# A change to a kernel

A Trainium2 kernel in raw Bass. Each change is traced through the code before it is run; then its result is given, and at the end why.

## The inputs

From the reference program:

~~~python
D_MODEL = 1024
BATCH = 1
SEQ = 1024
DEPTH = 1
CHUNK = 64
Q_BLOCK = 128
NORM_EPS = 1e-6
GDN_HEADS = 4
GDN_HEAD_DIM = 128
GDN_WIDTH = GDN_HEADS * GDN_HEAD_DIM
CONV_WIDTH = 4
MLA_HEADS = 8
MLA_NOPE_DIM = 64
MLA_ROPE_DIM = 32
MLA_V_DIM = 64
MLA_Q_RANK = 256
MLA_KV_RANK = 128
MLA_WIDTH = MLA_HEADS * MLA_V_DIM
ROPE_THETA = 10000.0
MIX_WIDTH = GDN_WIDTH + MLA_WIDTH
D_FF = 4 * D_MODEL
IN_SIZES = (GDN_WIDTH, GDN_WIDTH, GDN_WIDTH, GDN_WIDTH, GDN_HEADS, GDN_HEADS,
            MLA_Q_RANK, MLA_KV_RANK, MLA_ROPE_DIM)
IN_WIDTH = 4 * GDN_WIDTH + 2 * GDN_HEADS + MLA_Q_RANK + MLA_KV_RANK + MLA_ROPE_DIM
CONV_WIDTH_2 = 512
CONV_GROUPS = 8
CONV_TAPS = 3
N_HEADS = 8
HEAD_DIM = 64
ATTN_WIDTH = N_HEADS * HEAD_DIM
D_FF_2 = 4 * D_MODEL
N_MOD = 6
EPS = 1e-6
IN_COLS = 3 * CONV_WIDTH_2 + 3 * ATTN_WIDTH + 2 * D_MODEL
_drawn_inputs = setup_inputs
def setup_inputs(seed=0):
    out = dict(first_inputs(seed))
    for name, value in second_inputs(seed + 1).items():
        if name != "x":
            out[name + "_2"] = value
    return out
def setup_inputs(seed=0):
    import zlib
    import numpy as np
    out = dict(_drawn_inputs(seed))
    spreads = {}
    factors = {'q_norm': 3.555,
     'b_ada_2': 5.437,
     'g_post_mix_2': 4.236,
     'g_pre_mlp_2': 4.196,
     'g_post_mlp_2': 4.137}
    for name, (base, spread) in spreads.items():
        noise = np.random.default_rng([zlib.crc32(name.encode()), seed]).standard_normal(out[name].shape)
        drawn = base * np.exp(spread * noise) if base else spread * noise
        out[name] = __import__('jax').numpy.asarray(drawn.astype(out[name].dtype))
    for name, factor in factors.items():
        out[name] = (out[name] * factor).astype(out[name].dtype)
    return out
~~~

## The kernel

This version passes the check below. Parts that the changes do not touch are left out, as marked.

~~~python
import math
from contextlib import ExitStack
import concourse.bass as bass
import numpy as np
from concourse import mybir
F32 = mybir.dt.float32
F32R = mybir.dt.float32r
I32 = mybir.dt.int32
ALU = mybir.AluOpType
ACT = mybir.ActivationFunctionType
AX_X = mybir.AxisListType.X
P = 128
D = 1024
SEQ = 1024
NT = SEQ // P
KD = D // P
HALF = 512
EPS = 1e-6
D_FF = 4 * D
GDN_HEADS = 4
CHUNK = 64
GDN_W = GDN_HEADS * P
CONV_W = 4
MLA_HEADS = 8
NOPE = 64
ROPE = 32
DQK = NOPE + ROPE
V_DIM = 64
# ... lines 29 to 37 left out
GDN_PANELS = 3 * GDN_HEADS
# ... lines 39 to 43 left out
SB_DIM = 64
# ... lines 45 to 53 left out
SB_PAIRS = SB_HEADS // 2
# ... lines 55 to 87 left out
    tiles = sorted(SB_ORDERS[i][4 * half:4 * half + 4])
# ... lines 89 to 93 left out
GDN_PAIRS = NT // 2
# ... lines 95 to 98 left out
def gdn_half(g):
    return slice(g * CHUNK, (g + 1) * CHUNK)
MLA_PAIRS = MLA_HEADS // 2
# ... lines 102 to 109 stand in the diff
    if half == 0:
        return (MLA_CHUNKS + 2) * i + 13 if i < MLA_PAIRS - 1 else (MLA_CHUNKS + 2) * MLA_PAIRS - 1
    return mla_chunk_count(i + 2, 1) + 1 if i < MLA_PAIRS - 2 else (MLA_CHUNKS + 2) * MLA_PAIRS - (2 if i == MLA_PAIRS - 2 else 0)
# ... lines 113 to 121 left out
C_ID, C_ONES, C_CSUM, C_STRICT, C_CHUNK = 0, 128, 256, 384, 512
LEVELS = (1, 2, 4, 8, 16, 32)
# ... lines 124 to 128 left out
C_SIGN = C_FREQ + 1
C_QUARTER = C_SIGN + 1
C_QUARTER_ANGLE = C_QUARTER + 1
N_CONST = C_QUARTER_ANGLE + 1
V_MIXPRE, V_FFNPRE, V_QN, V_KVN, V_CONV = 0, 8, 16, 18, 19
# ... lines 134 to 136 left out
N_VEC = V_CONV2 + CONV2_TAPS * (CONV2 // P)
N_BADA = N_MOD * KD
N_VEC2 = N_BADA + KD
def constants():
    c = np.zeros((P, N_CONST), np.float32)
    r, k = np.arange(P)[:, None], np.arange(P)[None, :]
    same = r // CHUNK == k // CHUNK
# ... lines 144 to 157 left out
    c[2 * ROPE:P, C_SIGN] = np.tile(np.repeat([-1.0, 1.0], ROPE // 2), 2)
# ... lines 159 to 161 left out
class Ring:
    SLOTS = 4
    def __init__(self, sem, total, raws, his, los, after=None):
        self.raw, self.hi, self.lo = raws, his, los
# ... lines 166 to 168 left out
        self.hi_done, self.split_done, self.used = sem("w_hi_done"), sem("w_split_done"), sem("w_slab_used")
# ... lines 170 to 175 left out
    def credit(self, eng):
        eng.sem_inc(self.split_done, self.SLOTS)
        eng.sem_inc(self.used, self.SLOTS)
    def start(self, sp):
        sp.wait_ge(self.split_done, self.SLOTS + self.base)
    def start_split(self, pool):
        pool.wait_ge(self.used, self.SLOTS + self.base)
# ... lines 183 to 189 left out
    def split(self, pool, n0, trips, j, width=1024):
        r, s = j % self.nraw, j % self.nslab
        pool.wait_ge(self.raw_full[r], trips * 16 + (self.fills[r] * 16 + 16))
        pool.wait_ge(self.used, n0 + (self.SLOTS + self.base + j - self.behind(n0, j, self.first_slab, self.nslab) + 1))
# ... lines 194 to 199 left out
    def ready(self, pe, n0, j):
        pe.wait_ge(self.split_done, n0 + (self.SLOTS + self.base + j + 1))
    def panel_done(self, eng, n0, j):
        eng.wait_ge(self.used, n0 + (self.SLOTS + self.base + j + 1))
class Chain:
    def __init__(self, eng, s):
        self.eng, self.s, self.base, self.n = eng, s, 0, 0
    def link(self, ins):
        ins.then_inc(self.s, 1)
        self.n += 1
        self.eng.wait_ge(self.s, self.base + self.n)
    def loop(self, i, per):
        self.start = self.base + self.n
        self.base, self.n, self.per = self.start + i * per, 0, per
    def end(self, trips):
        assert self.n == self.per, (self.n, self.per)
        self.base, self.n = self.start + trips * self.per, 0
def two_blocks(nc, d, out):
    ctx = ExitStack()
    with ctx:
        sems = {}
        def sem(name):
            if name not in sems:
                sems[name] = ctx.enter_context(nc.semaphore(name))
            return sems[name]
        SB0 = 16512
        def sb(name, kb, shape, dt=F32):
            t = nc.alloc_sbuf_tensor_at(name, list(shape), dt, offset=SB0 + int(kb * 1024))
            return t
        consts = sb("consts", 0, [P, N_CONST])
        vec = sb("vec_cols", 6.75, [P, N_VEC])
# ... lines 231 to 238 left out
        ones = consts[:, C_ONES:C_ONES + P]
# ... lines 240 to 251 left out
        in_hi = sb("in_hi", 57, [P, KD, SEQ], F32R)
        in_lo = sb("in_lo", 89, [P, KD, SEQ], F32R)
        qkv = sb("qkv_feat", 121, [P, GDN_PANELS, SEQ])
# ... lines 255 to 258 left out
        xpad = sb("conv_in", 199.25, [P, SEQ + CONV_W - 1])
        conv_y = sb("conv_y", 49, [P, SEQ])
        conv_t = sb("conv_tanh", 53, [P, SEQ])
        ss_gdn = sb("ss_gdn", 203.5, [P, NT, GDN_PANELS])
# ... lines 263 to 265 left out
        o_f = sb("mla_out_feat", 73, [P, MLA_PAIRS, SEQ])
        cq_f = sb("cq_feat", 89, [P, 2, SEQ])
        ckv_f = sb("ckv_feat", 97, [P, SEQ])
# ... lines 269 to 276 stand in the diff
        wq_rope = sb("wq_rope", 38, [P, 2, P])
        wk = sb("wk_pair", 39, [P, P])
        w_kv = sb("w_kv_all", 45, [P, 1024])
        sm_max, sm_neg, sm_sum, sm_rec = [sb(n, 40 + 0.0625 * x, [P, 2, NT])
                                          for x, n in enumerate(("sm_max", "sm_neg", "sm_sum", "sm_rec"))]
# ... lines 282 to 291 left out
        g_cum, g_rk, g_eps, g_eg, g_cd, g_cv = [g_tok[:, n * NT:(n + 1) * NT, :] for n in range(6)]
        g_arg, g_exp, g_sp, g_la, g_beta, g_tot, g_ekd, g_bk = [
# ... lines 294 to 296 left out
        G_CUM, G_KEY, G_EPS, G_EG, G_CD, G_CV = range(6)
# ... lines 298 to 321 left out
        e_last = sb("exp_g_last", 204.5, [P, NT, 2, GDN_HEADS])
# ... lines 323 to 354 left out
        ps = ctx.enter_context(nc.psum_tensor("ps", [P, 8, HALF], F32))
        R1 = Ring(sem, 8, raws[:3], slab_hi[:3], slab_lo[:3])
        R2 = Ring(sem, GDN_PANELS, raws[:3], slab_hi[:3], slab_lo[:3], R1)
        R3 = Ring(sem, 16, raws, slab_hi, slab_lo, R2)
# ... lines 359 to 403 left out
        def _(sp):
# ... lines 405 to 411 left out
            sp.dma_start(consts[:], d["consts"]).then_inc(sem("consts_in"), 16)
# ... lines 413 to 435 left out
                token_slab(m)
            R2.start(sp)
# ... lines 438 to 448 stand in the diff
                    c, r, x = (2 * i + h) * DQK, h * ROPE, 2 * ROPE + h * ROPE
                    parts = ((wq_nope[:, :, h * NOPE:(h + 1) * NOPE], w_q_up[:, :, c:c + NOPE]),
                             (wq_rope[:, :, r:r + ROPE], w_q_up[:, :, c + NOPE:c + DQK]),
                             (wq_rope[:, :, x:x + half], w_q_up[:, :, c + NOPE + half:c + DQK]),
                             (wq_rope[:, :, x + half:x + ROPE], w_q_up[:, :, c + NOPE:c + NOPE + half]),
                             (wk[:, h * NOPE:(h + 1) * NOPE], d["w_kv_up"][0][:, (2 * i + h) * P:(2 * i + h) * P + NOPE]))
                    for dst, src in parts:
                        sp.dma_start(dst, src).then_inc(sem("mla_w_in"), 16)
# ... lines 457 to 514 left out
        def _(pool):
            R1.credit(pool)
            pool.sem_inc(sem("conv_done"), 1)
            pool.sem_inc(sem("conv_in_done"), 2)
            pool.sem_inc(sem("ss_gdn_done"), 2)
# ... lines 520 to 548 left out
            R2.start_split(pool)
            for j in range(3):
                R2.split(pool, 0, 0, j)
            pool.wait_ge(sem("lat_sq_done"), 2 * NT)
            pool.tensor_scalar(lat_ms[:, 0:NT], lat_ss[:, 0:NT], 1.0 / Q_RANK, EPS, ALU.mult, ALU.add)
            pch.link(pool.tensor_scalar(lat_ms[:, NT:], lat_ss[:, NT:], 1.0 / KV_RANK, EPS, ALU.mult, ALU.add))
            pool.tensor_tensor(lat_rstd[:], lat_ms[:], half_neg[:, 0:2 * NT], ALU.pow).then_inc(sem("lat_rstd_done"), 1)
# ... lines 556 to 562 stand in the diff
                                        ALU.mult, ALU.add))
            expo = half_neg[:, 0:NT * GDN_HEADS].rearrange("p (t h) -> p t h", h=GDN_HEADS)
            pool.tensor_tensor(g_rk[:], g_rk[:], expo, ALU.pow).then_inc(sem("qk_norm_done"), 1)
            def each_block(mask):
                return consts[:, mask:mask + CHUNK].unsqueeze(1).broadcast_to([P, GDN_BLOCKS, CHUNK])
# ... lines 568 to 579 left out
            def gdn_out_rstd(i, a):
                pool.wait_ge(sem("o_ss_done"), 2 * i + a + 2)
                pool.sem_inc(sem("wait_carrier"), 1)
                pool.tensor_tensor(o_ms[:], o_ss[:], g_blk[:, G_EPS, 2 * i + a, :], ALU.add).then_inc(sem("o_ms_done"), 1)
                pool.wait_ge(sem("o_ms_done"), 2 * i + a + 1)
                pool.tensor_tensor(o_rstd[:], o_ms[:], half_neg[:, 0:GDN_HEADS], ALU.pow).then_inc(sem("o_rstd_done"), 1)
            def gdn_pair(i):
                last = i == GDN_PAIRS - 1
# ... lines 588 to 605 left out
            pool.wait_ge(sem("e_last_done"), 2)
# ... lines 607 to 623 left out
            def projection_splits(ring, following, post, pre, first=0):
# ... lines 625 to 641 left out
                for t in range(NT):
                    ins = pool.memset(acc[:, t, :], 0.0)
                ins.then_inc(sem("ffn_acc"), 4)
# ... lines 645 to 680 left out
        def _(pe):
# ... lines 682 to 697 left out
            def panel(hi, lo, a_hi, a_lo, banks, nk, done, halves=(0, 1), ready=None):
                for h in halves:
                    o = ps[:, banks[h], :]
                    cols = slice(h * HALF, (h + 1) * HALF)
                    for k in range(nk):
                        w = slice(k * P, (k + 1) * P)
                        if ready:
                            ready(k)
                        pe.matmul(o, hi[:, w], a_hi[:, k, cols], start=(k == 0), stop=False)
                        pe.matmul(o, hi[:, w], a_lo[:, k, cols], start=False, stop=False)
                        mm = pe.matmul(o, lo[:, w], a_hi[:, k, cols], start=False, stop=(k == nk - 1))
                    if done[h]:
                        mm.then_inc(done[h], 1)
            def token_chunk(ring, n0, width, a_hi, a_lo, bank_free, done):
                for j in range(4):
                    ring.ready(pe, 0, n0 + j)
                    hi, lo = ring.hi[(n0 + j) % ring.nslab], ring.lo[(n0 + j) % ring.nslab]
                    for t in range(NT):
# ... lines 716 to 725 left out
                        if t == NT - 1:
                            mm.then_inc(ring.used, 1)
# ... lines 728 to 732 left out
            pe.transpose(ps[:, 4, 256:256 + N_VEC2], vec2_rows[0:N_VEC2, :], consts[0:N_VEC2, C_ID:C_ID + N_VEC2])\
# ... lines 734 to 738 left out
                    pe.wait_ge(sem("vec_cols_done"), 2)
                    turn("n1", x_tok, 1, scaled("n1", 1))
                    turn_done("n1", 1)
# ... lines 742 to 763 stand in the diff
                elif b < 6:
                    pe.wait_ge(sem("conv_in_done"), GDN_PANELS + b // 2)
# ... lines 766 to 789 stand in the diff
                    pe.wait_ge(sem("mla_w_in"), 160 * (i + 1))
                if i and n in (2, 3):
                    pe.wait_ge(sem("proj_read"), 8 * i + 2 * n - 1)
                elif n == 4 and i > 1:
                    pe.wait_ge(sem("mla_o_done"), 2 * (i - 1) + 1)
                elif i and n == 5:
                    pe.wait_ge(sem("proj_read"), 8 * i + 7)
                out = ps[:, MLA_BANKS[n] if i else MLA_FIRST_BANKS[n], :]
                if n < 4:
                    w = (wq_nope, wq_rope)[n // 2]
                    for k in range(2):
                        mm = pe.matmul(out, w[:, k, :], cq_f[:, k, cols], start=(k == 0), stop=(k == 1))
                else:
                    mm = pe.matmul(out, wk[:], ckv_f[:, cols], start=True, stop=True)
                mm.then_inc(sem("mla_proj"), 1)
            def mla_scores(i, s):
                t, h = s // 2, s % 2
                n = (t + 1) * P
# ... lines 808 to 815 stand in the diff
                for f in range((n + HALF - 1) // HALF):
                    w = min(HALF, n - f * HALF)
                    mm = pe.matmul(ps[:, 2 * h + f, 0:w], q_f[i % 2][h][0:DQK, t * P:(t + 1) * P],
                                   k_f[i % 2][h][0:DQK, f * HALF:f * HALF + w], start=True, stop=True)
                mm.then_inc(sem("mla_scores"), 1)
            def mla_turn(i, s):
                pe.wait_ge(sem("mla_exp_done"), SB_ITEMS * i + s + 3)
                for n, g in enumerate(sb_groups(s)):
# ... lines 824 to 839 left out
            def mla_sums(i, half):
                if half == 0 and i < MLA_PAIRS - 1:
                    pe.wait_ge(sem("proj_read"), 8 * (i + 1) + 9)
# ... lines 843 to 851 left out
            def mla_pair(i):
                before, last = (i - 1 if i else None), i == MLA_PAIRS - 1
                for s in range(SB_ITEMS):
# ... lines 855 to 863 left out
                        mla_sums(before, 1)
                    elif s in MLA_STEPS and not last:
# ... lines 866 to 875 stand in the diff
                if s % 2 == 0:
                    mla_outputs(MLA_PAIRS - 1, (s - SB_LAG_PV) // 2)
# ... lines 878 to 880 left out
            def tile_cols(i, a):
                return slice((2 * i + a) * P, (2 * i + a + 1) * P)
# ... lines 883 to 890 left out
            def gdn_prepare(i, a):
# ... lines 892 to 898 left out
                for h in range(2):
                    for g in range(2):
                        la = g_la[:, t, 2 * g + h:2 * g + h + 1].broadcast_to([P, CHUNK])
# ... lines 902 to 964 left out
            def gdn_pair(i):
# ... lines 966 to 968 left out
                for n in range(1, len(LEVELS)):
                    old, f_old, last = t_slot(i, n - 1), (n - 1 + i) % 2, n == len(LEVELS) - 1
# ... lines 971 to 1187 left out
                        pe.wait_ge(sem("proj_read"), 4 * i + (4 * MLA_HEADS + n + 1))
# ... lines 1189 to 1195 left out
                    mm.then_inc((sem("panel_half"), R8.used)[h], 1)
# ... lines 1197 to 1200 left out
                    pe.wait_ge(sem("proj_read"), 4 * i + (4 * MLA_HEADS + 4))
# ... lines 1202 to 1283 left out
        def _(act):
# ... lines 1285 to 1301 left out
            def norm_full(tag, h, hi, scale=None, bias=None, nk=KD, ks=None):
                for k in ks or range(nk):
# ... lines 1304 to 1306 left out
                    if bias:
                        if n >= 4:
                            act.wait_ge(sem("turn_split"), TURNS[tag] + n - 3)
                        ins = act.activation(norm_tmp[n % 4][:], bank, ACT.Identity, bias=bias(k), scale=scale(k))
                    elif scale:
                        ins = act.activation(hi[:, k, h * HALF:(h + 1) * HALF], bank, ACT.Copy, scale=scale(k))
                    else:
                        ins = act.copy(hi[:, k, h * HALF:(h + 1) * HALF], bank)
                    ins.then_inc(sem("turn_read"), 1)
            for h, tiles in enumerate((EARLY, LATE)):
# ... lines 1317 to 1319 left out
                if h == 0:
                    act.wait_ge(sem("vec_turned"), 1)
                    act.copy(vec[:], ps[:, 4, 0:N_VEC]).then_inc(sem("vec_cols_done"), 1)
                    act.copy(vec2[:], ps[:, 4, 256:256 + N_VEC2]).then_inc(sem("vec_cols_done"), 1)
                    act.wait_ge(sem("vec_cols_done"), 2)
                norm_full("n1", h, in_hi, mix_pre_gain)
            for t in range(NT):
# ... lines 1327 to 1332 left out
                act.activation(gate_tanh[t % 2][:], ps[:, t, :], ACT.Tanh, scale=0.5).then_inc(sem("gate_tanh_done"), 1)
            for t in range(NT):
# ... lines 1335 to 1338 left out
                act.copy(lat[:, t, 0:TAIL_W], ps[:, t, 0:TAIL_W]).then_inc(sem("lat_done"), 1)
# ... lines 1340 to 1348 left out
            act.activation(trig[:], trig[:], ACT.Sin).then_inc(sem("rope_sin_done"), 1)
            act.wait_ge(sem("g_min_done"), 1)
            act.activation(g_exp[:], g_la[:], ACT.Exp).then_inc(sem("g_exp_done"), 1)
            act.activation(ea_b[:], a_log_b[:], ACT.Exp).then_inc(sem("g_exp_done"), 1)
            act.wait_ge(sem("g_exp1_done"), 1)
# ... lines 1354 to 1394 stand in the diff
                act.wait_ge(sem("mla_proj"), mla_chunk_count(i, n))
                for h in range(2):
                    act.copy((q_f if n < 2 else k_f)[i % 2][h][0:NOPE, cols],
                             ps[h * NOPE:(h + 1) * NOPE, MLA_BANKS[n] if i else MLA_FIRST_BANKS[n], :]).then_inc(sem("proj_read"), 1)
# ... lines 1399 to 1407 left out
            def mla_probs_out(i, s):
                for n, g in enumerate(sb_groups(s)):
# ... lines 1410 to 1413 left out
                    act.copy(probs_t[g % 4][:, 0:w], ps[:, 4 + g % 2, 0:w]).then_inc(sem("mla_pt_done"), 1)
            def mla_out(i, half):
                act.wait_ge(sem("mla_pv"), NT * i + 4 * half + 4)
                act.copy(o_f[:, i, half * HALF:(half + 1) * HALF], ps[:, 6, :]).then_inc(sem("mla_o_copied"), 1)
            def mla_pair(i):
                before, last = (i - 1 if i else None), i == MLA_PAIRS - 1
                for s in range(SB_ITEMS):
                    mla_exp(i, s, before)
                    if s - 1 in MLA_STEPS and MLA_STEPS.index(s - 1) not in (2, 3) and not last:
# ... lines 1423 to 1426 left out
                        mla_out(before, 1)
                    if s == 11:
# ... lines 1429 to 1434 stand in the diff
                mla_probs_out(MLA_PAIRS - 1, s)
            mla_out(MLA_PAIRS - 1, 1)
            def gdn_flat(tile):
                return tile[:].rearrange("p h t -> p (h t)")
            def gdn_squares(i, a):
                act.wait_ge(sem("o_taken"), 2 * i + a + 2)
                act.wait_ge(sem("o_ss_done"), 2 * i + a + 1)
                for n in range(GDN_BLOCKS):
                    ins = act.activation(o_sq[:, n, :], o_s[:, n, :], ACT.Square, accum_out=o_ss[:, n:n + 1])
                ins.then_inc(sem("o_ss_done"), 1)
            def block_bank(b, half=0):
                return ps[:, b, 2 * P * half:2 * P * (half + 1)].rearrange("p (n t) -> p n t", n=GDN_BLOCKS)
            def gdn_inter(i, k):
# ... lines 1448 to 1450 left out
                for h in range(2):
                    n = 2 * h + c
                    ins = act.activation(o_i[a][:, n, :], ps[:, 6, (2 + h) * P:(3 + h) * P], ACT.Copy,
                                         scale=g_blk[:, G_EG, 2 * i + a, n:n + 1])
                ins.then_inc(sem("o_inter_done"), 1)
            def gdn_decay(i, a):
                b, e = GDN_FIRST_BANKS[a] if i == 0 else 4, e_d[i % 2][a]
                act.wait_ge(sem("kk_prod"), 2 * i + a + 2)
                for n in range(GDN_BLOCKS):
                    ins = act.activation(e[:, n, :], block_bank(b, 1)[:, n, :], ACT.Relu,
                                         bias=g_blk[:, G_CUM, 2 * i + a, n:n + 1], scale=-1.0)
                ins.then_inc(sem("decay_arg_done"), 1)
                act.wait_ge(sem("decay_arg_done"), 2 * i + a + 1)
                act.activation(e[:], e[:], ACT.Exp, scale=-1.0).then_inc(sem("decay_done"), 1)
            def gdn_first(i, a):
                act.wait_ge(sem("t0_turned"), 2 * i + a + 1)
                act.copy(t_f[i % 2][a][:], block_bank(2 + a)).then_inc(sem("t0_done"), 1)
            def gdn_pair(i):
                more = i < GDN_PAIRS - 1
                for n in range(1, len(LEVELS)):
                    if i and n < len(LEVELS) - 1:
                        gdn_inter(i - 1, n - 1)
                    for a in range(2):
                        act.wait_ge(sem("y_prod"), 10 * i + (2 * (n - 1) + a + 1))
                        act.copy(y_s[a][:], block_bank(a)).then_inc(sem("y_done"), 1)
# ... lines 1476 to 1484 left out
                for a in range(2):
                    act.wait_ge(sem("wu_prod"), 4 * i + 2 * a + 1)
                    act.copy(w_t[a][:].rearrange("p (g h) t -> p g (h t)", g=2), ps[:, 2:4, 0:2 * P]).then_inc(sem("wu_done"), 1)
                    act.wait_ge(sem("wu_prod"), 4 * i + 2 * a + 2)
                    act.copy(gdn_flat(u_s[a]), ps[:, a, :]).then_inc(sem("wu_done"), 1)
# ... lines 1490 to 1496 left out
            def mla_hi(i):
                act.copy(mixt_hi[:, GDN_HEADS + i, :], o_f[:, i, :]).then_inc(sem("mla_o_copied"), 1)
# ... lines 1499 to 1511 left out
            def out_projection(ring, run, post, pre, scale, bias=None):
                def take(half, c, t):
# ... lines 1514 to 1517 left out
                    act.copy(acc[:, 4 * half + t, c * HALF:(c + 1) * HALF], ps[:, 4 * c + t, :]).then_inc(sem("mixed_done"), 1)
# ... lines 1519 to 1625 left out
                    act.wait_ge(sem("panel_half"), 2 * i + (GDN_PANELS + j + 1))
# ... lines 1627 to 1629 left out
                    .then_inc(sem("proj_read"), 1)
# ... lines 1631 to 1708 left out
        def _(dve):
            ch = Chain(dve, sem("dve_chain"))
            def norm_split(tag, h, hi, lo, gain=None, nk=KD, ks=None):
                cols = slice(h * HALF, (h + 1) * HALF)
                for k in ks or range(nk):
                    n = h * nk + k
                    bank, upper = ps[:, turn_bank(tag, h, k), :], hi[:, k, cols].bitcast(F32)
                    if tag in SHIFTED:
                        dve.wait_ge(sem("turn_hi_done"), 2 * KD * SHIFTED.index(tag) + n + 1)
                        ins = dve.tensor_tensor(lo[:, k, cols], norm_tmp[n % 4][:], upper, ALU.subtract)
                    else:
                        dve.wait_ge(sem("turn_read"), TURNS[tag] + n + 1)
                        if gain:
                            ins = dve.scalar_tensor_tensor(lo[:, k, cols], bank, gain(k), upper, ALU.mult, ALU.subtract)
                        else:
                            ins = dve.tensor_tensor(lo[:, k, cols], bank, upper, ALU.subtract)
                    ins.then_inc(sem("turn_split"), 1)
# ... lines 1726 to 1755 left out
            dve.tensor_scalar(trig[rot, :], trig[rot, :], -PI_BELOW, None, ALU.max).then_inc(sem("rope_arg_done"), 1)
            dve.memset(conv_t[:], 0.0).then_inc(sem("conv_sq_done"), 1)
# ... lines 1758 to 1760 left out
            dve.tensor_scalar(g_la[:], g_arg[:], 40.0, None, ALU.min).then_inc(sem("g_min_done"), 1)
            dve.wait_ge(sem("g_exp_done"), 1)
            dve.tensor_scalar(g_u[:], g_exp[:], 1.0, None, ALU.add).then_inc(sem("g_exp1_done"), 1)
# ... lines 1764 to 1771 left out
            dve.scalar_tensor_tensor(g_la[:], g_sp[:], -1.0, eab, ALU.mult, ALU.mult).then_inc(sem("log_a_done"), 1)
# ... lines 1773 to 1777 left out
            half = ROPE // 2
            dve.tensor_tensor(lat[:, :, LAT_CQ:LAT_CKV], lat[:, :, LAT_CQ:LAT_CKV], by_tile(0, Q_RANK), ALU.mult)
            dve.tensor_tensor(lat[:, :, LAT_CKV:LAT_KR], lat[:, :, LAT_CKV:LAT_KR], by_tile(NT, KV_RANK), ALU.mult)
            dve.tensor_copy(lat[:, :, TAIL_W:TAIL_W + half], lat[:, :, LAT_KR + half:LAT_KR + ROPE])
            dve.tensor_copy(lat[:, :, TAIL_W + half:TAIL_W + ROPE], lat[:, :, LAT_KR:LAT_KR + half])\
                .then_inc(sem("lat_norm_done"), 1)
            dve.wait_ge(sem("rope_sin_done"), 1)
# ... lines 1785 to 1824 stand in the diff
                cols = slice(n * HALF, (n + 1) * HALF)
                bank = ps[:, MLA_BANKS[2 + n] if i else MLA_FIRST_BANKS[2 + n], :]
                dve.wait_ge(sem("mla_proj"), mla_chunk_count(i, 2 + n))
                dve.tensor_tensor(rope_t[both, HALF:SEQ], bank[swaps, :], trig[swaps, cols], ALU.mult)
                ch.link(dve.tensor_tensor(rope_t[both, 0:HALF], bank[both, :], trig[both, cols], ALU.mult))
                for h in range(2):
                    r = slice(h * ROPE, (h + 1) * ROPE)
                    ins = dve.tensor_tensor(q_f[i % 2][h][rr, cols], rope_t[r, 0:HALF], rope_t[r, HALF:SEQ], ALU.add)
                ins.then_inc(sem("mla_rope_done"), 1)
                dve.wait_ge(sem("mla_rope_done"), 2 * i + n + 1)
# ... lines 1835 to 1846 left out
            def mla_out(i, half):
                dve.wait_ge(sem("mla_proj"), mla_sum_count(i, half))
                dve.wait_ge(sem("mla_o_copied"), 2 * i + half + 1)
                cols = slice(half * HALF, (half + 1) * HALF)
                dve.tensor_tensor(o_f[:, i, cols], o_f[:, i, cols], ps[:, 7, :], ALU.mult).then_inc(sem("mla_o_done"), 1)
            def mla_pair(i):
                before, last = (i - 1 if i else None), i == MLA_PAIRS - 1
                for s in range(SB_ITEMS):
                    if s + 1 < SB_ITEMS:
# ... lines 1856 to 1861 stand in the diff
                        mla_out(before, 1)
                    if s == 9:
# ... lines 1864 to 1866 left out
                    if s - 1 in MLA_STEPS[2:4] and not last:
                        mla_rotate(i + 1, MLA_STEPS.index(s - 1) - 2)
            for n in range(2):
                mla_rotate(0, n)
# ... lines 1871 to 1878 stand in the diff
            dve.wait_ge(sem("g_exps_done"), 2)
            dve.tensor_scalar(g_cv[:], g_cv[:], 0.5, None, ALU.mult)
            ch.link(dve.tensor_tensor(g_rk[:], g_bk[:], g_rk[:], ALU.mult))
            dve.tensor_tensor(g_cd[:], g_rk[:], g_ekd[:], ALU.mult).then_inc(sem("g_scales_done"), 1)
            dve.wait_ge(sem("g_scales_done"), 1)
            for c in range(2):
                for g in range(2):
                    ins = dve.tensor_copy(g_blk[gdn_half(g), :, :, c::2].rearrange("p s t h -> p (s t) h"),
                                          g_tok[gdn_half(c), :, 2 * g:2 * g + 2])
            ins.then_inc(sem("g_scales_done"), 1)
# ... lines 1889 to 1927 left out
            def gdn_take_out(i, a):
                dve.wait_ge(sem("o_prod"), 2 * i + a + 1)
                dve.wait_ge(sem("o_inter_done"), 4 * i + 2 * a + 2)
                dve.tensor_tensor(o_s[:], bank(7), o_i[a][:], ALU.add).then_inc(sem("o_taken"), 1)
            def gdn_out(i, a):
                t = 2 * i + a
                dve.wait_ge(sem("o_rstd_done"), t + 1)
                for c in range(2):
                    for g in range(2):
                        ins = dve.tensor_tensor(o_n[gdn_half(c), 2 * g:2 * g + 2, :], o_s[gdn_half(g), c::2, :],
# ... lines 1938 to 1953 left out
            def gdn_pair(i):
# ... lines 1955 to 1957 left out
                for n in range(1, len(LEVELS)):
                    old, new, f_new, last = t_slot(i, n - 1), t_slot(i, n), (n + i) % 2, n == len(LEVELS) - 1
# ... lines 1960 to 1967 left out
                    for a in range(2):
                        dve.wait_ge(sem("zt_prod"), 10 * i + (2 * (n - 1) + a + 1))
                        ins = dve.tensor_tensor(t_r[new][a][:], t_r[old][a][:], block_bank(a), ALU.subtract)
# ... lines 1971 to 2120 left out
                def tap(w):
                    return vec[:, bass.ds(V_CONV2 + w * CONV2_PANELS + i, 1)]
# ... lines 2123 to 2231 left out
~~~

## The check

Each version is built for the chip and then run in the instruction-level simulator with its race detector on. The run must end, and the outputs must be finite and agree with the reference within bounds. A version can fail by a data race, a semaphore race, a deadlock, NaN or inf, wrong values, a read of memory that it has not written, or a refusal by the build. The simulator fills memory that was never written with NaN and refuses most reads of bytes that still belong to an earlier tile.

## Change 1, to the kernel above

~~~diff
--- before.py
+++ after.py
@@ -102,8 +102,11 @@
 MLA_CHUNKS = 6
 MLA_STEPS = (0, 1, 3, 4, 5, 7)
 MLA_BANKS = (1, 3, 1, 3, 7, 7)
-MLA_FIRST_BANKS = (7, 6, 5, 4, 3, 1)
+MLA_FIRST_BANKS = (7, 0, 1, 2, 3, 6)
+MLA_FIRST_FEATS = (2, 4, 4, 4, 5, 6)
+LAT_GROUPS = ((0, 0), (1, 0), (0, 1), (1, 1), (2, 0), (2, 1), (3, 0), (3, 1))
 LAT_BANKS = (7, 0, 1, 2, 3, 6, 4, 5)
+V_BANKS = (4, 5, 7, 0, 1, 2, 3, 6)
 def mla_chunk_count(i, n):
     return MLA_CHUNKS * i + n + 1 if i < 2 else (MLA_CHUNKS + 2) * i - 3 + n + 1 + (1 if n >= 2 else 0)
 def mla_sum_count(i, half):
@@ -269,8 +272,8 @@
         trig = sb("rope_trig", 21, [P, SEQ])
         v_t = sb("v_tok", 101, [P, NT, MLA_HEADS, V_DIM])
         rope_t = sb("rope_tmp", 117, [P, SEQ])
-        q_f = [[sb(f"q_feat{x}{h}", kb, [P, SEQ]) for h, kb in enumerate(kbs)] for x, kbs in enumerate(((49, 29), (185, 189)))]
-        k_f = [[sb(f"k_feat{x}{h}", kb, [P, SEQ]) for h, kb in enumerate(kbs)] for x, kbs in enumerate(((53, 33), (193, 45)))]
+        q_f = [[sb(f"q_feat{x}{h}", kb, [P, SEQ]) for h, kb in enumerate(kbs)] for x, kbs in enumerate(((57, 29), (185, 189)))]
+        k_f = [[sb(f"k_feat{x}{h}", kb, [P, SEQ]) for h, kb in enumerate(kbs)] for x, kbs in enumerate(((61, 33), (193, 45)))]
         probs = [sb(f"probs{i}", kb, [P, SEQ]) for i, kb in enumerate((9, 13, 17, 25))]
         probs_t = [sb(f"probs_t{i}", kb, [P, HALF]) for i, kb in enumerate((41, 43, 199.25, 201.25))]
         wq_nope = sb("wq_nope", 37, [P, 2, P])
@@ -438,11 +441,13 @@
             with sp.Fori(0, GDN_PANELS // 3) as i:
                 for j in range(3):
                     R2.load(sp, 3 * i, j, panel_view, w_in[:, :, bass.ds((3 * i + j) * P, P)])
-            R2.panel_done(sp, 0, GDN_PANELS - 1)
+            R2.panel_done(sp, 0, GDN_PANELS - 2)
             w_q_up = d["w_q_up"][0].rearrange("(k p) n -> p k n", p=P)
-            sp.dma_start(w_kv[:], d["w_kv_up"][0]).then_inc(sem("w_kv_in"), 16)
             half = ROPE // 2
             for i in range(MLA_PAIRS):
+                if i == 1:
+                    R2.panel_done(sp, 0, GDN_PANELS - 1)
+                    sp.dma_start(w_kv[:], d["w_kv_up"][0]).then_inc(sem("w_kv_in"), 16)
                 if i:
                     sp.wait_ge(sem("mla_proj"), mla_chunk_count(i - 1, MLA_CHUNKS - 1))
                 for h in range(2):
@@ -556,7 +561,7 @@
             with pool.Fori(0, GDN_PANELS // 3 - 1) as i:
                 for j in range(3):
                     R2.split(pool, 3 * i + 3, i + 1, j)
-            pool.wait_ge(sem("ss_gdn_done"), GDN_PANELS + 2)
+            pool.wait_ge(sem("ss_gdn_done"), 2 * GDN_HEADS + 3)
             pool.tensor_scalar(g_eps[:], ss_gdn[:, :, 1:1 + GDN_HEADS], EPS * P * P, 4 * EPS * EPS * P * P, ALU.mult, ALU.add)\
                 .then_inc(sem("qk_norm_done"), 1)
             pch.link(pool.tensor_scalar(g_rk[:], ss_gdn[:, :, 1 + GDN_HEADS:1 + 2 * GDN_HEADS], 1.0, 4 * EPS,
@@ -742,22 +747,34 @@
             token_chunk(R1, 0, HALF, in_hi, in_lo, late_half, sem("gate_prod"))
             token_chunk(R1, 4, TAIL_W, in_hi, in_lo, lambda t: pe.wait_ge(sem("gate_silu"), t + 1), sem("tail_prod"))
             pe.wait_ge(sem("lat_done"), NT)
-            with pe.Fori(0, GDN_PANELS // 3) as i:
+            def gdn_panel(i, j):
+                p = 3 * i + j
+                R2.ready(pe, 3 * i, j)
+                pe.wait_ge(sem("conv_in_done"), p + 1)
+                b = 2 * j
+                panel(R2.hi[j], R2.lo[j], in_hi, in_lo, (b, b + 1), KD, (sem("panel_half"), R2.used))
+                pe.wait_ge(sem("conv_sq_done"), p + 1)
+                pe.wait_ge(sem("ss_gdn_done"), p + 2)
+                for t in range(NT):
+                    mm = pe.matmul(ps[:, 6, t:t + 1], conv_t[:, t * P:(t + 1) * P], ones[:, 0:1],
+                                   start=True, stop=True)
+                mm.then_inc(sem("ss_prod"), 1)
+            with pe.Fori(0, GDN_PANELS // 3 - 1) as i:
                 for j in range(3):
-                    p = 3 * i + j
-                    R2.ready(pe, 3 * i, j)
-                    pe.wait_ge(sem("conv_in_done"), p + 1)
-                    b = 2 * j
-                    panel(R2.hi[j], R2.lo[j], in_hi, in_lo, (b, b + 1), KD, (sem("panel_half"), R2.used))
-                    pe.wait_ge(sem("conv_sq_done"), p + 1)
-                    pe.wait_ge(sem("ss_gdn_done"), p + 2)
-                    for t in range(NT):
-                        mm = pe.matmul(ps[:, 6, t:t + 1], conv_t[:, t * P:(t + 1) * P], ones[:, 0:1],
-                                       start=True, stop=True)
-                    mm.then_inc(sem("ss_prod"), 1)
+                    gdn_panel(i, j)
+            pe.wait_ge(sem("log_a_done"), 1)
+            n_gh = NT * GDN_HEADS
+            la = g_la[:].rearrange("p t h -> p (t h)")
+            for n, lhs, rows in ((0, C_ONES, slice(0, CHUNK)), (1, C_CSUM, slice(0, P)), (2, C_CHUNK, slice(0, P)),
+                                 (3, C_ONES, slice(CHUNK, P))):
+                mm = pe.matmul(ps[:, 7, n * n_gh:(n + 1) * n_gh], consts[rows, lhs:lhs + P], la[rows, :], start=True, stop=True)
+            mm.then_inc(sem("cumsum_prod"), 1)
+            for j in range(3):
+                gdn_panel(GDN_PANELS // 3 - 1, j)
             pe.wait_ge(sem("lat_norm_done"), 1)
-            for n, b in enumerate(LAT_BANKS):
-                kind, h = n // 2, n % 2
+            pe.wait_ge(sem("e_last_done"), 2)
+            pe.wait_ge(sem("cumsum_done"), 2)
+            for (kind, h), b in zip(LAT_GROUPS, LAT_BANKS):
                 c0, m = ((LAT_CQ, P), (LAT_CQ + P, P), (LAT_CKV, P), (LAT_KR - ROPE, 3 * ROPE))[kind]
                 if b == 6:
                     pe.wait_ge(sem("ss_gdn_done"), GDN_PANELS + 2)
@@ -766,24 +783,6 @@
                 for j in range(4):
                     mm = pe.transpose(ps[0:m, b, j * P:(j + 1) * P], lat[:, 4 * h + j, c0:c0 + m], ident)
                 mm.then_inc(sem("lat_turned"), 1)
-            pe.wait_ge(sem("w_kv_in"), 16)
-            pe.wait_ge(sem("lat_feat_done"), 6)
-            pe.wait_ge(sem("mla_k_rope_done"), 1)
-            w_v = w_kv[:].rearrange("p (h c) -> p h c", c=P)[:, :, NOPE:P]
-            for t in range(NT):
-                pe.matmul(ps[:, t, :].rearrange("p (h e) -> p h e", e=V_DIM), ckv_f[:, t * P:(t + 1) * P], w_v,
-                          start=True, stop=True).then_inc(sem("v_prod"), 1)
-            pe.wait_ge(sem("log_a_done"), 1)
-            pe.wait_ge(sem("v_done"), NT)
-            n_gh = NT * GDN_HEADS
-            la = g_la[:].rearrange("p t h -> p (t h)")
-            pe.matmul(ps[:, 0, 0:n_gh], consts[:, C_CSUM:C_CSUM + P], la, start=True, stop=True)
-            pe.matmul(ps[:, 0, n_gh:2 * n_gh], consts[:, C_CHUNK:C_CHUNK + P], la, start=True, stop=True)
-            for c in range(2):
-                rows = slice(c * CHUNK, (c + 1) * CHUNK)
-                mm = pe.matmul(ps[:, 1 + c, 0:n_gh], consts[rows, C_ONES:C_ONES + P], la[rows, :], start=True, stop=True)
-            mm.then_inc(sem("cumsum_prod"), 1)
-            pe.wait_ge(sem("cumsum_done"), 2)
             def mla_project(i, n):
                 cols = slice(n % 2 * HALF, (n % 2 + 1) * HALF)
                 if n == 0:
@@ -808,8 +807,8 @@
                 if s == 0:
                     pe.wait_ge(sem("proj_read"), 8 * i + 9)
                     pe.wait_ge(sem("mla_rope_done"), 2 * i + 2)
-                    if i == 0:
-                        pe.wait_ge(sem("mla_k_rope_done"), 4)
+                    if i < 2:
+                        pe.wait_ge(sem("mla_k_rope_done"), 2 * i + 2)
                 elif s in (8, 9) and i < MLA_PAIRS - 1:
                     pe.wait_ge(sem("mla_rope_done"), 2 * i + s - 5)
                 pe.wait_ge(sem("mla_exp_done"), SB_ITEMS * i + s + 1)
@@ -866,10 +865,20 @@
                         mla_project(i + 1, MLA_STEPS.index(s))
                     elif s == 12:
                         mla_sums(i, 0)
-            pe.wait_ge(sem("mla_k_rope_done"), 2)
             for n in range(MLA_CHUNKS):
+                pe.wait_ge(sem("lat_feat_done"), MLA_FIRST_FEATS[n])
                 mla_project(0, n)
+            pe.wait_ge(sem("w_kv_in"), 16)
+            w_v = w_kv[:].rearrange("p (h c) -> p h c", c=P)[:, :, NOPE:P]
+            for t, b in enumerate(V_BANKS):
+                name, count = (("mla_k_rope_done", 1), ("mla_k_rope_done", 1), ("proj_read", 3), ("proj_read", 5),
+                               ("mla_rope_done", 1), ("mla_rope_done", 2), ("proj_read", 7), ("proj_read", 9))[t]
+                pe.wait_ge(sem(name), count)
+                pe.matmul(ps[:, b, :].rearrange("p (h e) -> p h e", e=V_DIM), ckv_f[:, t * P:(t + 1) * P], w_v,
+                          start=True, stop=True).then_inc(sem("v_prod"), 1)
+            pe.wait_ge(sem("v_done"), 4)
             mla_scores(0, 0)
+            pe.wait_ge(sem("v_done"), NT)
             for i in range(MLA_PAIRS):
                 mla_pair(i)
             for s in range(SB_ITEMS, SB_ITEMS + SB_LAG_PV - 1):
@@ -1354,41 +1363,47 @@
             act.activation(g_sp[:], g_u[:], ACT.Ln).then_inc(sem("g_exp_done"), 1)
             act.activation(g_beta[:], lat[:, :, GDN_HEADS:2 * GDN_HEADS], ACT.Tanh, scale=0.5)\
                 .then_inc(sem("g_exp_done"), 1)
-            with act.Fori(0, GDN_PANELS // 3) as i:
-                for j in range(3):
-                    p = 3 * i + j
-                    b = 2 * j
-                    act.wait_ge(sem("panel_half"), p + 1)
-                    act.wait_ge(sem("conv_done"), p + 1)
-                    act.copy(xpad[:, CONV_W - 1:CONV_W - 1 + HALF], ps[:, b, :])
-                    R2.panel_done(act, 3 * i, j)
-                    act.copy(xpad[:, CONV_W - 1 + HALF:], ps[:, b + 1, :]).then_inc(sem("conv_in_done"), 1)
-                    act.wait_ge(sem("conv_done"), p + 2)
-                    act.wait_ge(sem("ss_prod"), p + 1)
-                    act.activation(conv_t[:], conv_y[:], ACT.Tanh, scale=0.5).then_inc(sem("conv_tanh_done"), 1)
+            def conv_panel(i, j):
+                p = 3 * i + j
+                b = 2 * j
+                last = isinstance(i, int) and j == 2
+                act.wait_ge(sem("panel_half"), p + 1)
+                act.wait_ge(sem("conv_done"), p + 1)
+                act.copy(xpad[:, CONV_W - 1:CONV_W - 1 + HALF], ps[:, b, :])
+                R2.panel_done(act, 3 * i, j)
+                act.copy(xpad[:, CONV_W - 1 + HALF:], ps[:, b + 1, :]).then_inc(sem("conv_in_done"), 1)
+                if last:
+                    for n in range(6):
+                        kind, h = LAT_GROUPS[n]
+                        dst = (cq_f[:, 0, :], cq_f[:, 1, :], ckv_f[:])[kind][:, h * HALF:(h + 1) * HALF]
+                        gain = V_QN + kind if kind < 2 else V_KVN
+                        act.wait_ge(sem("lat_turned"), n + 1)
+                        act.activation(dst, ps[:, LAT_BANKS[n], :], ACT.Copy, scale=vec[:, gain:gain + 1])\
+                            .then_inc(sem("lat_feat_done"), 1)
+                act.wait_ge(sem("conv_done"), p + 2)
+                act.wait_ge(sem("ss_prod"), p + 1)
+                act.activation(conv_t[:], conv_y[:], ACT.Tanh, scale=0.5).then_inc(sem("conv_tanh_done"), 1)
+                if not last:
                     act.wait_ge(sem("conv_silu_done"), p + 1)
                     act.activation(conv_t[:], qkv[:, p, :], ACT.Square)\
                         .then_inc(sem("conv_sq_done"), 1)
-            for n in range(6):
-                kind, h = n // 2, n % 2
-                dst = (cq_f[:, 0, :], cq_f[:, 1, :], ckv_f[:])[kind][:, h * HALF:(h + 1) * HALF]
-                gain = V_QN + kind if kind < 2 else V_KVN
-                act.wait_ge(sem("lat_turned"), n + 1)
-                act.activation(dst, ps[:, LAT_BANKS[n], :], ACT.Copy, scale=vec[:, gain:gain + 1]).then_inc(sem("lat_feat_done"), 1)
-            for t in range(NT):
-                act.wait_ge(sem("v_prod"), t + 1)
-                act.copy(v_t[:, t, :, :].rearrange("p h e -> p (h e)"), ps[:, t, :]).then_inc(sem("v_done"), 1)
+            with act.Fori(0, GDN_PANELS // 3 - 1) as i:
+                for j in range(3):
+                    conv_panel(i, j)
             act.wait_ge(sem("cumsum_prod"), 1)
             n_gh = NT * GDN_HEADS
             for c in range(2):
-                act.activation(e_last[:, :, c, :], ps[:, 1 + c, 0:n_gh].rearrange("p (t h) -> p t h", h=GDN_HEADS), ACT.Exp)\
+                act.activation(e_last[:, :, c, :], ps[:, 7, 3 * c * n_gh:(3 * c + 1) * n_gh].rearrange("p (t h) -> p t h", h=GDN_HEADS), ACT.Exp)\
                     .then_inc(sem("e_last_done"), 1)
-            act.copy(g_cum[:].rearrange("p t h -> p (t h)"), ps[:, 0, 0:n_gh]).then_inc(sem("cumsum_done"), 1)
-            act.copy(g_tot[:].rearrange("p t h -> p (t h)"), ps[:, 0, n_gh:2 * n_gh]).then_inc(sem("cumsum_done"), 1)
+            act.copy(g_cum[:].rearrange("p t h -> p (t h)"), ps[:, 7, n_gh:2 * n_gh]).then_inc(sem("cumsum_done"), 1)
+            act.copy(g_tot[:].rearrange("p t h -> p (t h)"), ps[:, 7, 2 * n_gh:3 * n_gh]).then_inc(sem("cumsum_done"), 1)
             act.wait_ge(sem("cumsum_done"), 2)
             act.activation(g_eg[:], g_cum[:], ACT.Exp).then_inc(sem("g_exps_done"), 1)
+            conv_panel(GDN_PANELS // 3 - 1, 0)
             act.wait_ge(sem("g_tail_done"), 1)
             act.activation(g_ekd[:], g_ekd[:], ACT.Exp).then_inc(sem("g_exps_done"), 1)
+            conv_panel(GDN_PANELS // 3 - 1, 1)
+            conv_panel(GDN_PANELS // 3 - 1, 2)
             scale = float(DQK) ** -0.5
             def mla_take(i, n):
                 cols = slice(n % 2 * HALF, (n % 2 + 1) * HALF)
@@ -1429,6 +1444,9 @@
                         mla_out(i, 0)
             for n in (0, 1, 4, 5):
                 mla_take(0, n)
+            for t, b in enumerate(V_BANKS):
+                act.wait_ge(sem("v_prod"), t + 1)
+                act.copy(v_t[:, t, :, :].rearrange("p h e -> p (h e)"), ps[:, b, :]).then_inc(sem("v_done"), 1)
             for i in range(MLA_PAIRS):
                 mla_pair(i)
             for s in range(SB_ITEMS - SB_LAG_TURN, SB_ITEMS):
@@ -1785,40 +1803,46 @@
             ch.link(dve.tensor_scalar(trig[rot, :], trig[rot, :], consts[rot, C_SIGN:C_SIGN + 1], None, ALU.mult))
             dve.wait_ge(sem("lat_sq_done"), 2 * NT)
             ch.link(dve.memset(xpad[:, 0:CONV_W - 1], 0.0))
-            with dve.Fori(0, GDN_PANELS // 3) as i:
+            rr, kr, swap = slice(NOPE, DQK), slice(ROPE, 2 * ROPE), slice(2 * ROPE, 3 * ROPE)
+            def key_rotation():
+                for h in range(2):
+                    cols = slice(h * HALF, (h + 1) * HALF)
+                    dve.wait_ge(sem("lat_turned"), 7 + h)
+                    b = LAT_BANKS[6 + h]
+                    dve.tensor_tensor(rope_t[rr, cols], ps[swap, b, :], trig[swap, cols], ALU.mult)
+                    ch.link(dve.tensor_tensor(k_f[0][0][rr, cols], ps[kr, b, :], trig[kr, cols], ALU.mult))
+                dve.tensor_tensor(k_f[0][0][rr, :], k_f[0][0][rr, :], rope_t[rr, :], ALU.add).then_inc(sem("mla_k_rope_done"), 1)
+                dve.wait_ge(sem("mla_k_rope_done"), 1)
+                dve.tensor_copy(k_f[0][1][rr, :], k_f[0][0][rr, :]).then_inc(sem("mla_k_rope_done"), 1)
+            def conv_panel(i, j):
+                p = 3 * i + j
+                dve.wait_ge(sem("conv_in_done"), p + 3)
+                def tap(w):
+                    return vec[:, bass.ds(V_CONV + w * GDN_PANELS + p, 1)]
+                ch.link(dve.tensor_scalar(conv_y[:], xpad[:, 0:SEQ], tap(0), None, ALU.mult))
+                dve.wait_ge(sem("ss_prod"), p + 1)
+                dve.tensor_copy(ss_gdn[:, :, p], ps[:, 6, 0:NT]).then_inc(sem("ss_gdn_done"), 1)
+                for w in range(1, CONV_W):
+                    ins = dve.scalar_tensor_tensor(conv_y[:], xpad[:, w:w + SEQ], tap(w), conv_y[:],
+                                                   ALU.mult, ALU.add)
+                    if w < CONV_W - 1:
+                        ch.link(ins)
+                    else:
+                        ins.then_inc(sem("conv_done"), 1)
+                if isinstance(i, int) and j == 2:
+                    key_rotation()
+                dve.wait_ge(sem("conv_tanh_done"), p + 1)
+                dve.scalar_tensor_tensor(qkv[:, p, :], conv_t[:], 1.0, conv_y[:], ALU.add, ALU.mult)\
+                    .then_inc(sem("conv_silu_done"), 1)
+            with dve.Fori(0, GDN_PANELS // 3 - 1) as i:
                 ch.loop(i, 9)
                 for j in range(3):
-                    p = 3 * i + j
-                    dve.wait_ge(sem("conv_in_done"), p + 3)
-                    def tap(w):
-                        return vec[:, bass.ds(V_CONV + w * GDN_PANELS + p, 1)]
-                    ch.link(dve.tensor_scalar(conv_y[:], xpad[:, 0:SEQ], tap(0), None, ALU.mult))
-                    for w in range(1, CONV_W):
-                        ins = dve.scalar_tensor_tensor(conv_y[:], xpad[:, w:w + SEQ], tap(w), conv_y[:],
-                                                       ALU.mult, ALU.add)
-                        if w < CONV_W - 1:
-                            ch.link(ins)
-                        else:
-                            ins.then_inc(sem("conv_done"), 1)
-                    dve.wait_ge(sem("conv_tanh_done"), p + 1)
-                    dve.scalar_tensor_tensor(qkv[:, p, :], conv_t[:], 1.0, conv_y[:], ALU.add, ALU.mult)\
-                        .then_inc(sem("conv_silu_done"), 1)
-                    dve.wait_ge(sem("ss_prod"), p + 1)
-                    dve.tensor_copy(ss_gdn[:, :, p], ps[:, 6, 0:NT]).then_inc(sem("ss_gdn_done"), 1)
-                ch.end(GDN_PANELS // 3)
-            rr, kr, swap = slice(NOPE, DQK), slice(ROPE, 2 * ROPE), slice(2 * ROPE, 3 * ROPE)
-            dve.wait_ge(sem("conv_sq_done"), GDN_PANELS + 1)
-            for h in range(2):
-                cols = slice(h * HALF, (h + 1) * HALF)
-                dve.wait_ge(sem("lat_turned"), 7 + h)
-                b = LAT_BANKS[6 + h]
-                dve.tensor_tensor(rope_t[rr, cols], ps[swap, b, :], trig[swap, cols], ALU.mult)
-                ch.link(dve.tensor_tensor(k_f[0][0][rr, cols], ps[kr, b, :], trig[kr, cols], ALU.mult))
-            dve.tensor_tensor(k_f[0][0][rr, :], k_f[0][0][rr, :], rope_t[rr, :], ALU.add).then_inc(sem("mla_k_rope_done"), 1)
-            dve.wait_ge(sem("mla_k_rope_done"), 1)
-            dve.tensor_copy(k_f[0][1][rr, :], k_f[0][0][rr, :]).then_inc(sem("mla_k_rope_done"), 1)
+                    conv_panel(i, j)
+                ch.end(GDN_PANELS // 3 - 1)
             dve.wait_ge(sem("cumsum_done"), 2)
             dve.tensor_tensor(g_ekd[:], g_tot[:], g_cum[:], ALU.subtract).then_inc(sem("g_tail_done"), 1)
+            for j in range(3):
+                conv_panel(GDN_PANELS // 3 - 1, j)
             scale = float(DQK) ** -0.5
             both, swaps = slice(0, 2 * ROPE), slice(2 * ROPE, P)
             def mla_rotate(i, n):
@@ -1856,6 +1880,9 @@
                         mla_max(i, s + 1)
                     elif not last:
                         mla_max(i + 1, 0)
+                    if i == 0 and s == 5:
+                        dve.wait_ge(sem("v_prod"), NT)
+                        dve.tensor_copy(k_f[1][1][rr, :], k_f[0][0][rr, :]).then_inc(sem("mla_k_rope_done"), 1)
                     if before is not None and s == 1:
                         mla_rec(before, 1)
                     if before is not None and s == 3:
@@ -1871,8 +1898,6 @@
             dve.wait_ge(sem("lat_turned"), 8)
             dve.wait_ge(sem("g_exp_done"), 4)
             dve.tensor_copy(k_f[1][0][rr, :], k_f[0][0][rr, :]).then_inc(sem("mla_k_rope_done"), 1)
-            dve.wait_ge(sem("v_prod"), NT)
-            dve.tensor_copy(k_f[1][1][rr, :], k_f[0][0][rr, :]).then_inc(sem("mla_k_rope_done"), 1)
             dve.wait_ge(sem("qk_norm_done"), 2)
             ch.link(dve.reciprocal(g_cv[:], g_rk[:]))
             ch.link(dve.tensor_tensor(g_bk[:], g_beta[:], g_rk[:], ALU.mult))
~~~

### Trace

**Step 1. Hunks in order.**
- Constants: MLA_FIRST_BANKS becomes (7,0,1,2,3,6). MLA_FIRST_FEATS, LAT_GROUPS and V_BANKS are new.
- SBUF: q_f[0][0] moves 49→57 KiB and k_f[0][0] moves 53→61, both inside in_hi (57..89).
- SP: the wait before the MLA weights drops from panel 11 to panel 10. The w_kv load moves into i==1, behind panel 11.
- Pool: the ss_gdn_done threshold goes 14→11.
- PE: the last three panels are peeled, the cumsum moves before them into bank 7, latent transposes are reordered, and V comes after the first projections. mla_k_rope_done waits change.
- ACT: the last three panels are peeled, the latent copies go inside the last one, the last Square is dropped, and e_last/cumsum and V copies move.
- DVE: the ss copy moves earlier, key rotation goes inside panel 11, g_ekd is earlier, and the k_f[1][1] copy goes to pair 0, s==5.

**Step 2. Conv handshake.** Does the earlier ss copy block? At p=0, conv_in_done reaches 2+1=3, tap 0 runs, then DVE waits ss_prod 1. PE needs conv_sq_done 1 (the memset) and ss_gdn_done 2 (the Pool credits). At p=5, PE needs conv_sq_done 6, which is the Square of p=4, issued by ACT before its p=5 work, and ss_gdn_done 7, the copy of p=4. At p=11 PE needs conv_sq_done 12 = 1 + Squares of 0..10. The skipped twelfth Square is not needed there. The removed DVE wait for 13 is the only printed one of that value. Chain links are 3 per panel, 9 per trip, matching `ch.loop(i, 9)`, and `end(3)` matches three trips.

**Step 3. Pool threshold.** The matmul at p sums the squares of p-1, so columns 1..8 hold panels 0..7. Column 8 is copied at p=8: 2+9=11 = 2*GDN_HEADS+3. Columns 9..11, written later, are disjoint bytes from the columns read.

**Step 4. Cumsum.** Is bank 7 free and is g_la ready? PE waited lat_done NT, and panels use banks 0..5 with ss in 6. log_a_done is incremented by DVE before its loop. The four outputs take columns 0..31 (ones, rows 0-63), 32..63 (CSUM), 64..95 (CHUNK) and 96..127 (ones, rows 64-127). ACT reads `3 * c * n_gh`: 0 and 96, then 32..64 as g_cum and 64..96 as g_tot, all matching. Each has start=True and nothing accumulates, so cleared bits do no harm. The Trainium skill's PSUM page says different row tiles may not write one bank together. The rows 0-63 and rows 64-127 matmuls are separated by two full-height matmuls, which use every row group and so fall between them. Bank 7 is next written by the first latent transpose, behind e_last_done 2 and cumsum_done 2, so all four ACT reads are over.

**Step 5. Peeled order, deadlock?** ACT after nine panels waits cumsum_prod, which PE issues without panel 9. DVE waits cumsum_done 2, from ACT, and computes g_ekd. ACT's panel 9 needs conv_done 10 = 1+9, already given. g_tail_done is issued by DVE before its panel 9. No cycle.

**Step 6. Last panel.** ACT fills xpad (conv_in_done 14), then waits lat_turned 1..6. Transposes go to 7,0,1,2,3,6,4,5. Banks 0,1 need 12 (panel 9 read: 2+10), banks 2,3 need 13, banks 4,5 need 14, and bank 6 needs ss_gdn_done 14. The last comes from DVE at p=11, which needs conv_in_done 14 and ss_prod 12, neither behind ACT's latent work. DVE then increments conv_done to 13, rotates keys on lat_turned 7 and 8 (kind 3, banks 4 and 5), and waits for tanh. ACT's tanh needs conv_done 13 and ss_prod 12. It finishes.

**Step 7. New addresses.** Does k_f[0][0] at 61 hit in_hi while PE reads it? It is written after lat_turned 7, behind every panel matmul; the TensorE page has matmuls finish in program order. q_f[0][0] at 57 is written after mla_proj, later still. conv_y and conv_t (49, 53) stay untouched while the last silu reads them. o_f begins at 73. GDN tile addresses are left out.

**Step 8. Projections.** n=0 reads cq_f half 0, groups (0,0),(1,0): feats 2, and bank 7 was read at feat 1. n=1 needs groups 3 and 4: feats 4, bank 0 read at 2. n=2 and 3 use banks 1 and 2, read at 3 and 4. n=4 needs ckv half 0: feat 5, bank 3. n=5: feat 6, bank 6. Weights: ten DMAs give 160, and pair 1's wait for mla_proj 6.

**Step 9. SP order.** Does w_kv behind panel 11 stall pair 0? It is issued after pair 0's weights and before the mla_proj wait; V waits w_kv_in 16. The slab addresses are left out, so whether 37..39.5 belongs to a slot freed by panel 10 cannot be read.

**Step 10. V banks.** Banks 4,5: mla_k_rope_done 1 follows both DVE reads. Scores ask proj_read 8i+9 after eight reads, so its base is 1. Bank 7 needs 3 (take n=0), bank 0 needs 5, bank 3 needs 7 and bank 6 needs 9, in ACT order 0,1,4,5. Banks 1,2: mla_rope_done 1 and 2, from the rotations that read those banks. Then mla_scores(0,0) writes bank 0, V's fourth, behind v_done 4. Everything else is behind v_done 8.

**Step 11. Key rope counts.** Rotation gives 1 and 2, k_f[1][0] gives 3, k_f[1][1] gives 4. Pair 0 scores wait 2 and pair 1's wait 4. The fourth comes at s==5 of pair 0, before DVE's mla_max(1,0). It overlays w_kv at 45, and `dve.wait_ge(sem("v_prod"), NT)` protects that read. Pairs 2 and 3 reuse the stored rope rows.

**Step 12. The dropped silu order.** Who sees qkv panel 11 written? Later DVE increments such as mla_rope_done follow it on DVE's strict FIFO, and PE waits on them before scores and hence before GDN.

**Step 13. Gates with weaker meaning.** Pool's later wait e_last_done 2, and its work after 11, now open while panels 9..11 still read in_hi, in_lo and the slabs. What Pool writes there (the mask lines and those after e_last_done) is left out. If one of those tiles overlays in_hi, in_lo or conv space and no other wait orders its write, a data race follows; no printed line shows this.

**Step 14. Weighing.** Every printed count, bank and feature threshold agrees. The riskiest new access is key rotation's write to k_f[0][0] inside in_hi, closed by `dve.wait_ge(sem("lat_turned"), 7 + h)`. The remaining doubt is the unseen Pool writes behind the earlier gates, which would show as a data race. A pass is forecast.

Verdict before the run: it passes the check (chance of passing: 75 in 100).

### Result

The version failed with a data race.

~~~text
PsumBankConflict: PSUM bank conflict (core 0): PE WRITE(ps) and the earlier PE WRITE(ps) both use PSUM bank 7, partitions 0-31, and nothing orders them: the earlier instruction is PE instruction #955 and engine PE is only synchronized with PE instructions through #898. PSUM collision: two Tensor Engine matmuls from different row tiles (stationary operands at SBUF partitions 0 and 64, tiling mode 64x128) write the same PSUM bank quadrant (partitions 0-127 and 0-127) without ordering. The PE array runs different row tiles of one tiling mode concurrently; on trn2 this is NRT error 1004 (PSUM_COLLISION) at 4 or more fp32 columns per matmul and silently wrong sums at 1-2 columns.
Prior Instruction I-2837 :  PE Matmult wait:S[log_a_done]>=1 out=[dt.float32@ps_set+3584:[[4096, 128], [1, 32]]] in=[dt.float32@g_log_a_141_set:[[32, 64], [1, 32]], dt.float32@consts_49_set+128:[[1284, 64], [1, 128]]] start_tensor_calc=True stop_tensor_calc=True tile_size=(64, 128) tile_position=(0, 0) 
Current Instruction I-2840 :  PE Matmult out=[dt.float32@ps_set+3680:[[4096, 128], [1, 32]]] in=[dt.float32@g_log_a_141_set+2048:[[32, 64], [1, 32]], dt.float32@consts_49_set+82304:[[1284, 64], [1, 128]]] start_tensor_calc=True stop_tensor_calc=True tile_size=(64, 128) tile_position=(64, 0)  update:S[cumsum_prod]++1
~~~

## Trying a fix

The message names two PE writes of bank 7: I-2837, byte 3584, tile_position (0, 0), and I-2840, byte 3680, (64, 0). They are n=0 and n=3 of the new cumsum loop: 3 * 32 fp32 columns lie 96 * 4 = 384 bytes apart by column, so n=3 starts at 3584 + 384 = 3968 in element-width terms; the printed 3680 is 3584 + 96, counted in elements. Before the change, `1 + c` gave them separate banks. Step 4 trusted the two full-height matmuls between, but the check does not take queue order as ordering different row tiles of one tiling mode. The repair must make n=3 wait for n=0's completion. Other banks hold panels or sums, so a PE wait on `cumsum_prod` serves; ACT must then await 2. No other printed pair shows this slip.

~~~diff
--- before.py
+++ after.py
@@ -768,5 +768,9 @@
             for n, lhs, rows in ((0, C_ONES, slice(0, CHUNK)), (1, C_CSUM, slice(0, P)), (2, C_CHUNK, slice(0, P)),
                                  (3, C_ONES, slice(CHUNK, P))):
+                if n == 3:
+                    pe.wait_ge(sem("cumsum_prod"), 1)
                 mm = pe.matmul(ps[:, 7, n * n_gh:(n + 1) * n_gh], consts[rows, lhs:lhs + P], la[rows, :], start=True, stop=True)
+                if n == 0:
+                    mm.then_inc(sem("cumsum_prod"), 1)
             mm.then_inc(sem("cumsum_prod"), 1)
             for j in range(3):
@@ -1391,5 +1395,5 @@
                 for j in range(3):
                     conv_panel(i, j)
-            act.wait_ge(sem("cumsum_prod"), 1)
+            act.wait_ge(sem("cumsum_prod"), 2)
             n_gh = NT * GDN_HEADS
             for c in range(2):
~~~

The fourth matmul now starts only after the first has completed, so both row tiles are ordered in bank 7. Its own increment follows the PE wait, and ACT's threshold of 2 counts both. The first matmul depends on nothing later, so no deadlock arises. A left-out wait on `cumsum_prod` would be weakened. The larger doubt is a race hidden behind the first fault, likely in left-out Pool writes or slab addresses. Chance of passing: 77 in 100.

The patched version passed the check.

The run confirms that the added wait orders the two row tiles, and no second fault showed; it was not run on a chip. The patch cures the fault, and `n == 3` was queued after `n == 0` anyway. "byte 3584" is false: the offsets count elements (7 * 512), so 3968 is meaningless. "must make n=3 wait" is too strong: separate banks, with waits for earlier reads, would serve. The forecast's "likely" guesses at left-out lines.

## Why change 1 failed

The PSUM page of the Trainium skill lets different row tiles into one bank only under software synchronization; disjoint columns do not help. Separate banks protected the old lines.

On a chip, adjacent row tiles would collide, with error 1004 at this width. Whether two full-height matmuls between them already prevent that was not run on a chip here, so this check does not settle the harm.

The trace in hindsight. Step 4 went wrong. It found the right pair and the right rule, then closed with "separated by two full-height matmuls, which use every row group and so fall between them". That took the matmuls queued in between for synchronization between the two row tiles; the check does not accept them as such, and the TensorE page describes matmuls of different row groups running concurrently.

Step 14's "Every printed count, bank and feature threshold agrees" inherits the error. Step 7 is incomplete: key rotation also writes `rope_t` at 117 KiB, inside `in_lo`, but the same `lat_turned` wait covers it. The doubt in step 13 was not a named fault; the patched version still lets `e_last_done` reach 2 before panels 9 to 11, and its check reported no race there.

To carry over. When a change packs matmul outputs into one PSUM bank, list the start partition and height of each stationary operand and the partitions of each output; two different row tiles of one tiling mode that would write one bank quadrant need separate banks or quadrants, or a wait or an explicit drain that orders the second after the first has completed; disjoint columns or full-height matmuls in between do not satisfy the check.
